# A change to a kernel

A Trainium2 kernel in raw Bass. Each change is traced through the code before it is run; then its result is given, and at the end why.

## The inputs

From the reference program:

~~~python
D_MODEL = 1024
BATCH = 1
SEQ = 256
DEPTH = 2
MEM_LEN = 256
MLA_HEADS = 8
MLA_NOPE_DIM = 64
MLA_ROPE_DIM = 32
MLA_V_DIM = 64
Q_LORA_RANK = 384
KV_LORA_RANK = 256
ROPE_THETA = 10000.0
DIL_HEADS = 8
DIL_HEAD_DIM = 64
DIL_PATTERNS = ((128, 1), (512, 4), (2048, 16))
N_BUCKETS = 32
MAX_DISTANCE = 2048
X_HEADS = 4
X_HEAD_DIM = D_MODEL // X_HEADS
D_FF = 4 * D_MODEL
Q_BLOCK = 128
EPS = 1e-6
MLA_WIDTH = MLA_HEADS * MLA_V_DIM
DIL_WIDTH = DIL_HEADS * DIL_HEAD_DIM
MIX_WIDTH = MLA_WIDTH + DIL_WIDTH
MLA_QK_DIM = MLA_NOPE_DIM + MLA_ROPE_DIM
IN_WIDTH = Q_LORA_RANK + KV_LORA_RANK + MLA_ROPE_DIM + 3 * DIL_WIDTH
DEPTH_2 = 1
D_MIX = D_MODEL
HEAD_DIM = 64
SG_WIDTH = D_MIX // 2
SG_GROUPS = SG_WIDTH // HEAD_DIM
SG_CHUNK = 128
NSA_WIDTH = D_MIX - SG_WIDTH
NSA_HEADS = NSA_WIDTH // HEAD_DIM
NSA_KV_HEADS = 2
NSA_GROUP = NSA_HEADS // NSA_KV_HEADS
KV_WIDTH = NSA_KV_HEADS * HEAD_DIM
N_BRANCH = 3
CMP_BLOCK = 32
CMP_STRIDE = 16
CMP_HIDDEN = 256
SLC_BLOCK = 64
def setup_inputs(seed=0):
    out = dict(first_inputs(seed))
    for name, value in second_inputs(seed + 1).items():
        if name != "x":
            out[name + "_2"] = value
    return out
def setup_inputs(seed=0):
    import zlib
    import numpy as np
    out = dict(_drawn_inputs(seed))
    spreads = {}
    factors = {'norm_mix_g_2': 2.695,
     'sg_ln_g_2': 8.0,
     'sg_ln_b_2': 8.0,
     'sg_b_2': 2.82,
     'q_norm_g_2': 8.0,
     'k_norm_g_2': 8.0,
     'cmp_b1_2': 8.0,
     'cmp_b2_2': 8.0,
     'mix_out_g_2': 3.217,
     'norm_mem_g_2': 8.0,
     'mem_kv_norm_g_2': 8.0,
     'mem_q_norm_g_2': 8.0,
     'mem_k_norm_g_2': 8.0,
     'norm_ffn_g_2': 7.173}
    for name, (base, spread) in spreads.items():
        noise = np.random.default_rng([zlib.crc32(name.encode()), seed]).standard_normal(out[name].shape)
        drawn = base * np.exp(spread * noise) if base else spread * noise
        out[name] = __import__('jax').numpy.asarray(drawn.astype(out[name].dtype))
    for name, factor in factors.items():
        out[name] = (out[name] * factor).astype(out[name].dtype)
    return out
~~~

## The kernel

This version passes the check below. Parts that the changes do not touch are left out, as marked.

~~~python
from contextlib import ExitStack
import numpy as np
import concourse.bass as bass
from concourse import mybir
F32 = mybir.dt.float32
F32R = mybir.dt.float32r
I32 = mybir.dt.int32
ALU = mybir.AluOpType
ACT = mybir.ActivationFunctionType
AX = mybir.AxisListType
P = 128
T = 256
# ... lines 13 to 16 left out
DEPTH = 2
# ... lines 18 to 33 left out
C_IDENT, C_SEL, C_BLOCK, C_CAUSAL = 0, 128, 256, 384
# ... lines 35 to 38 left out
C_END = 1228
def shape_constants():
    c = np.zeros((P, C_END), np.float32)
    p = np.arange(P)
    c[:, C_IDENT:C_IDENT + P] = np.eye(P)
    for m in range(64, P):
        for r in (64 + m % 32, 96 + m % 32):
            c[r, C_SEL + m] = 1.0
    c[:, C_BLOCK:C_BLOCK + P] = (p[:, None] // 64 == p[None, :] // 64)
    key = np.arange(T)
    c[:, C_CAUSAL:C_CAUSAL + T] = np.where(key[None, :] - P <= p[:, None], 0.0, NEG)
    d = 255 - np.arange(512)
    near = np.maximum(d, 0)
    large = 16 + (np.log(np.maximum(near, 1).astype(np.float32) / np.float32(16))
                  / np.float32(np.log(128.0)) * np.float32(16)).astype(np.int32)
    bucket = np.where(near < 16, near, np.minimum(large, 31))
    times = ((d >= 0) & (d <= 128)) * 1.0 + ((d >= 0) & (d % 4 == 0)) + ((d >= 0) & (d % 16 == 0))
    lnm = np.where(times > 0, np.log(np.maximum(times, 1.0)), NEG)
    for b in range(32):
        c[b, C_ONEHOT:C_ONEHOT + 512] = bucket == b
    c[32, C_ONEHOT:C_ONEHOT + 512] = lnm
    inv = (np.float32(10000.0) ** (-np.arange(16, dtype=np.float32) / np.float32(16))).astype(np.float32)
    c[:, C_COL] = inv[p % 16]
    cos, sin = (p >= 64) & (p < 96), p >= 96
    c[:, C_COL + 1] = np.where(cos, -1.0, 0.0)
    c[:, C_COL + 2] = np.where(sin, np.where(p < 112, -1.0, 1.0), 0.0)
    c[:, C_COL + 3] = np.where(sin, 0.0, np.pi / 2)
    c[:, C_COL + 4] = EPS
    c[:, C_COL + 5] = 64 * EPS
    c[:, C_COL + 6] = 128 * EPS
    c[:, C_COL + 7] = 4 * EPS
    c[:, C_PART:C_PART + 4] = p[:, None] // 32 == np.arange(4)[None, :]
    for i in range(TI):
        t = i * P + p
        n = np.arange(32)
        c[:, C_CMP + 32 * i:C_CMP + 32 * i + 32] = np.where(
            (n[None, :] < 15) & (16 * n[None, :] + 31 <= t[:, None]), 0.0, NEG)
    return c
N_MIX, N_MEM, N_KV, N_FFN, N_B1, N_MQ, N_MK, N_SGB, N_Q, N_K, N_B2, N_POS, N_ROWS = (
    0, 8, 16, 24, 32, 36, 37, 38, 46, 47, 50, 52, 84)
N_CMP = 15
GELU_A, GELU_B = 0.044715, (2 / np.pi) ** 0.5
PER = {
    "slab_used": 64, "stat_mm": 7, "kpe_mm": 1, "scores": 16, "p_turned": 16, "pv": 16, "o_turned": 8,
    "first_bank": 5,
    "sumsq": 12,
    "slab_hi": 64, "act_hi": 32, "square": 24, "root": 7, "c_square": 1, "c_hi": 5, "kpe": 1,
    "v_evac": 6, "probs": 16, "pt_a": 8, "xkv_evac": 8, "o_hi": 8, "a_evac": 12, "h_sq": 16,
    "slab_lo": 64, "act_lo": 32, "rstd": 7, "gains": 1, "g_next": 1, "rope_k": 1, "z_evac": 20, "c_norm": 2,
    "c_lo": 5, "biased": 12, "neg_max": 16, "pt_v": 8, "o_evac": 8, "rinv": 8, "o_lo": 8,
    "x_part": 12, "x_new": 24, "up_scaled": 16, "h_lo": 16,
}
CREDIT = ["slab_lo", "root", "a_evac", "up_scaled", "x_new"]
TE_ORDER = (
    [("pair", 0), ("stat", 0), ("slab", 2), ("slab", 3), ("slab", 4), ("slab", 5), ("stat", 1),
     ("slab", 6), ("kpe", 0), ("slab", 7)] + [("scores", u) for u in range(4)] + [("slab", 8), ("slab", 9),
     ("turn", 0), ("scores", 4), ("turn", 1), ("pv", 0), ("scores", 5), ("turn", 2), ("pv", 1), ("slab", 10),
     ("turn", 3), ("pv", 2), ("turn", 4), ("pv", 3), ("slab", 11), ("turn", 5), ("pv", 4), ("pv", 5)]
    + [("scores", u) for u in range(6, 10)] + [("slab", 12), ("ot", 0), ("ot", 1), ("slab", 13), ("slab", 14),
     ("slab", 15), ("turn", 6), ("scores", 10), ("turn", 7), ("pv", 6), ("scores", 11), ("turn", 8), ("pv", 7),
     ("slab", 16), ("turn", 9), ("pv", 8), ("turn", 10), ("pv", 9), ("slab", 17), ("turn", 11), ("pv", 10),
     ("pv", 11), ("slab", 18), ("ot", 2), ("ot", 3), ("slab", 19)]
    + [("slab", s) for s in range(20, 24)] + [("stat", 2), ("pair", 24), ("stat", 3), ("slab", 26),
     ("slab", 27)] + [("scores", u) for u in range(12, 16)] + [("turn", 12), ("turn", 13), ("pv", 12),
# ... lines 103 to 108 stand in the diff
     ("slab", 10), ("hs", 3)]
    + [("scores", u) for u in range(4)] + [("slab", 11), ("slab", 12), ("turn", 0), ("scores", 4), ("turn", 1),
     ("pv", 0), ("scores", 5), ("turn", 2), ("pv", 1), ("slab", 13), ("turn", 3), ("pv", 2), ("turn", 4), ("pv", 3),
     ("slab", 14), ("turn", 5), ("pv", 4), ("pv", 5)]
    + [("vturn", 0), ("cscores", 0), ("cscores", 1)] + [("mem", b) for b in range(4)]
    + [("scores", u) for u in range(6, 10)] + [("slab", 15), ("sgu", 0), ("sgu", 1), ("slab", 16), ("hs", 4), ("hs", 5),
     ("cturn", 0), ("cpv", 0), ("cpv", 1), ("turn", 6), ("scores", 10), ("turn", 7), ("pv", 6), ("scores", 11),
     ("turn", 8), ("pv", 7), ("slab", 17), ("turn", 9), ("pv", 8), ("turn", 10), ("pv", 9), ("turn", 11), ("pv", 10),
     ("pv", 11), ("slab", 18)] + [("ot", b) for b in range(4)]
    + [("slab", s) for s in range(19, 23)] + [("pair", 23), ("stat", 1), ("hs", 6), ("hs", 7)]
    + [("scores", u) for u in range(12, 16)] + [("turn", 12), ("turn", 13), ("pv", 12), ("turn", 14), ("pv", 13),
     ("turn", 15), ("pv", 14), ("pv", 15)] + [("ot", 4), ("ot", 5)]
    + [("slab", 25), ("slab", 26), ("pair", 27), ("stat", 2)] + [("slab", s) for s in range(29, 51)]
    + [("out", 0)] + [("slab", s) for s in range(51, 55)] + [("out", 1)] + [("slab", s) for s in range(55, 59)]
    + [("out", 2), ("out", 3)])
def slab_banks_2(s):
    if s < 5:
        return [(f"y{s}", "y_evac", s + 1)]
    if s in (5, 7):
        return [(f"ch{(s - 5) // 2}", "ch_rows", (s - 5) // 2 + 1)]
    if s in (6, 8):
        return []
    if s == 9:
        return [("gates", "gate_exp", 1)]
    if s == 10:
        return [("kc", "kc_evac", 3)]
    if s < 15:
        return [(f"g{s - 11}", "g_evac", s - 10)]
    if s < 17:
        return [(f"mk{s - 15}", "mk_evac", s - 14)]
    if s < 19:
        return [(f"mv{s - 17}", "mv_evac", s - 16)]
    if s < 23:
        return [(f"w{s - 19}", "w_evac", s - 18)]
    if s < 25:
        return [(f"mq{s - 23}", "mq_evac", s - 22)]
    if s < 27:
        return [(f"mo{b}", "w_evac", 5 + b) for b in (2 * (s - 25), 2 * (s - 25) + 1)]
    if s < 43:
        return [(f"up{s - 27}", "up_scaled", s - 26)]
    b, c = divmod(s - 43, 4)
    return [(f"down{b}", "w_evac", 9 + b)] if c == 0 else []
def bank_uses_2():
    uses = []
    for kind, n in TE_ORDER_2:
        if kind == "slab":
            uses += slab_banks_2(n)
        elif kind == "pair":
            uses += slab_banks_2(n) + slab_banks_2(n + 1)
        elif kind == "scores":
            uses.append((f"scores{n}", "biased" if n < 12 else "probs", n + 1))
        elif kind == "turn":
            uses.append((f"turn{n}", *pt_signal(n)))
        elif kind == "pv":
            b, opens, _ = o_bank_2(n)
            if opens:
                uses.append((f"o{b}", "o_evac", b + 1))
        elif kind == "cpv":
            uses.append((f"oc{n}", "b_part", n + 1))
        elif kind == "mem":
            uses.append((f"mem{n}", "act_lo", 10 + 2 * n))
        else:
            signal = {"stat": "root", "sgw": "sgw_evac", "hs": "hs_root", "vturn": "vblk", "cht": "ch_evac",
                      "cscores": "c_biased", "sgu": "sgu_evac", "cturn": "cturn_evac", "ot": "o_lo", "out": "out_evac"}[kind]
# ... lines 173 to 188 left out
def slab_banks(s):
# ... lines 190 to 197 left out
    if s == 11:
        return [("uk0", "z_evac", 14), ("uk1", "z_evac", 16), ("uv0", "v_evac", 5), ("uv1", "v_evac", 6)]
# ... lines 200 to 207 left out
def bank_uses():
    uses = []
    for kind, n in TE_ORDER:
        if kind == "slab":
            uses += slab_banks(n)
        elif kind == "pair":
# ... lines 214 to 218 left out
        elif kind == "scores":
            uses.append((f"scores{n}", "biased", n + 1) if n < 12 else (f"scores{n}", "probs", n + 1))
        elif kind == "turn":
            uses.append((f"turn{n}", *pt_signal(n)))
        elif kind == "ot":
            uses.append((f"ot{n}", "o_lo", n + 1))
# ... lines 225 to 243 left out
def build(nc, A, out):
    ctx = ExitStack()
    with ctx:
# ... lines 247 to 257 left out
        cst = sb("cst", [P, C_END])
# ... lines 259 to 298 left out
        i_load = {n: sem("i_" + n) for n in ("cst", "x", "mem", "gains", "pos", "relb", "rows", "skew", "toep", "gains_2",
                                         "ident", "first_gain")}
# ... lines 301 to 315 left out
        ident = cst[:, C_IDENT:C_IDENT + P]
        sel = cst[:, C_SEL:C_SEL + P]
        ones = sb("ones", [P, P])
        causal = cst[:, C_CAUSAL:C_CAUSAL + T]
        eps = cst[:, C_COL + 4:C_COL + 5]
# ... lines 321 to 392 left out
        def split_views(s, dst, src):
# ... lines 394 to 404 left out
            return [(d[:, :, x0:x1], r[:, :, y0:y1]) for (x0, x1), (y0, y1) in pieces]
# ... lines 406 to 420 left out
        def split_lo(dve, layer, s):
# ... lines 422 to 424 left out
            for (d, r), (h, _) in zip(pieces(sp, w_lo[:, slot(layer, s)], raw[:, s % RAW]),
# ... lines 426 to 428 left out
        USES = bank_uses()
        NU = len(USES)
# ... lines 431 to 435 left out
        def bank(use, layer=0):
            return banks[(INDEX_2 if second(layer) else INDEX)[use] % N_BANKS]
        def open_bank(pe, layer, use):
            n = (INDEX_2 if second(layer) else INDEX)[use] - N_BANKS
            if second(layer) and n >= 0:
                _, name, count = USES_2[n]
                if name in once:
                    pe.wait_ge(once[name], count)
                else:
                    pe.wait_ge(sig[name], value(name, DEPTH, count))
                return bank(use, layer)
            while USES[n % NU] is None:
                n -= N_BANKS
            _, name, count = USES[n % NU]
            pe.wait_ge(sig[name], value(name, layer, count - (PER[name] if n < 0 else 0)))
            return bank(use, layer)
# ... lines 452 to 458 left out
        def columns_slab(pe, layer, s, o, src_hi, src_lo, ready=None, first=True, last=True):
# ... lines 460 to 469 left out
        def slab_pair(pe, layer, s, names, ready):
            outs = [open_bank(pe, layer, name) for name in names]
# ... lines 472 to 531 left out
        gates = rope[:, 128:176].rearrange("p (i h b) -> p i h b", i=TI, b=3)
# ... lines 533 to 540 left out
        kc = flat(qk_dil)[:, 1792:1856].rearrange("p (v n) -> p v n", v=2)
# ... lines 542 to 547 left out
        def _(sp):
            for name in CREDIT:
                sp.sem_inc(sig[name], PER[name])
            sp.dma_start(ident, A["shape_constants"][:, C_IDENT:C_IDENT + P]).then_inc(i_load["ident"], 16)
            sp.dma_start(q_t[:, :, :].rearrange("p a b -> p (a b)").rearrange("p (i n) -> p i n", i=TI),
                         A["x"][0].rearrange("(i p) n -> p i n", p=P)).then_inc(i_load["x"], 16)
            sp.dma_start(k_t[:, :, :].rearrange("p a b -> p (a b)").rearrange("p (i n) -> p i n", i=TI),
                         A["mem"][0].rearrange("(i p) n -> p i n", p=P)).then_inc(i_load["mem"], 16)
# ... lines 556 to 582 left out
        def _(pool):
# ... lines 584 to 645 left out
        def _(act):
            act.dma_start(cst[:, P:C_END], A["shape_constants"][:, P:C_END]).then_inc(i_load["cst"], 16)
# ... lines 648 to 655 left out
            act.wait_ge(i_load["mem"], 16)
# ... lines 657 to 659 left out
            act.wait_ge(i_load["cst"], 16)
# ... lines 661 to 677 left out
            def root_of(layer, stat, use, width, d=D):
                act.wait_ge(sig["stat_mm"], value("stat_mm", layer, stat + 1))
                act.activation(root[:, 0:width], bank(use, layer)[:, 0:width], ACT.Sqrt, scale=1.0 / d, bias=eps)\
# ... lines 681 to 713 left out
            def turned_out(layer, u):
                act.wait_ge(sig["p_turned"], value("p_turned", layer, u + 1))
                if u >= PT_RING:
                    act.wait_ge(sig["pv"], value("pv", layer, u - PT_RING + 1))
                act.activation(p_t[:, u % PT_RING, :], bank(f"turn{u}", layer)[:, :], ACT.Copy)\
                    .then_inc(sig["pt_a"], 1)
            def o_part(layer, b, tile0, i):
                act.wait_ge(sig["o_turned"], value("o_turned", layer, b + 1))
                act.activation(o_hi[:, tile0:tile0 + 4, P * i:P * i + P],
                               bank(f"ot{b}", layer)[:, :].rearrange("p (a t) -> p a t", a=4), ACT.Copy)\
# ... lines 724 to 737 left out
            with act.Fori(0, DEPTH) as layer:
# ... lines 739 to 815 left out
                for u in range(12, 16):
                    exps(layer, u, 2, T, 32 + 2 * (u - 12), halves(bank(f"scores{u}")[:, :]))
# ... lines 818 to 839 left out
            def head_root(n, width, scale, bias):
                act.wait_ge(once["hs_mm"], n + 1)
                act.activation(head_sq[:, n % 2, 0:width], bank(f"hs{n}", DEPTH)[:, 0:width], ACT.Sqrt,
# ... lines 843 to 875 left out
            eps_64, eps_128, eps_4 = (cst[:, C_COL + c:C_COL + c + 1] for c in (5, 6, 7))
# ... lines 877 to 914 left out
            for i in range(TI):
                ins = act.activation(gates[:, i], bank("gates", DEPTH)[:, 24 * i:24 * i + 24].rearrange(
# ... lines 917 to 949 left out
            for k in range(8):
                act.wait_ge(once["mem_turned"], k // 2 + 1)
                act.activation(act_hi[:, k], bank(f"mem{k // 2}", DEPTH)[:, T * (k % 2):T * (k % 2) + T], ACT.Copy,
# ... lines 953 to 1001 left out
            for u in range(12, 16):
                exps(DEPTH, u, 2, T, 32 + 2 * (u - 12), halves(bank(f"scores{u}", DEPTH)[:, :]))
# ... lines 1004 to 1024 left out
        def _(dve):
# ... lines 1026 to 1030 left out
            dve.wait_ge(i_load["cst"], 16)
            dve.wait_ge(i_load["pos"], 16)
            col = cst[:, C_COL:C_COL + 8]
# ... lines 1034 to 1073 left out
            def scaled(layer, use, dst, scale, slab=None, cols=None):
                if slab is not None:
                    dve.wait_ge(sig["slab_used"], value("slab_used", layer, slab + 1))
                b = bank(use)[:, :]
                dve.scalar_tensor_tensor(dst, halves(b), scale, twice(rstd[:, 0:T]), ALU.mult, ALU.mult)\
                    .then_inc(sig["z_evac"], 1)
            def bias_and_max(layer, u):
                i, heads, kt = (unit_2 if second(layer) else unit)(u % 6)
                n, w, step = len(heads), P * kt, heads.step
                dve.wait_ge(sig["scores"], value("scores", layer, u + 1))
# ... lines 1084 to 1090 left out
                dve.tensor_tensor(dst, bank(f"scores{u}", layer)[:, :].rearrange("p (h k) -> p h k", k=w), table,
# ... lines 1092 to 1096 left out
            def turned_out(layer, u):
                dve.wait_ge(sig["p_turned"], value("p_turned", layer, u + 1))
                if u >= PT_RING:
                    dve.wait_ge(sig["pv"], value("pv", layer, u - PT_RING + 1))
                dve.tensor_copy(p_t[:, u % PT_RING, :], bank(f"turn{u}", layer)[:, :]).then_inc(sig["pt_v"], 1)
            def o_out(layer, b, u, col, n):
# ... lines 1103 to 1105 left out
                dve.wait_ge(sig["pv"], value("pv", layer, u + 1))
# ... lines 1107 to 1113 left out
            def o_rest(layer, b, tile0, i):
                dve.wait_ge(sig["o_hi"], value("o_hi", layer, b + 1))
                t = slice(P * i, P * i + P)
                dve.tensor_tensor(o_lo[:, tile0:tile0 + 4, t], bank(f"ot{b}", layer)[:, :].rearrange(
                    "p (a t) -> p a t", a=4), o_hi[:, tile0:tile0 + 4, t].bitcast(F32), ALU.subtract)\
                    .then_inc(sig["o_lo"], 1)
            def residual(layer, stat, norm, a_first, gain, next_first, next_gain, next_gains=g_cur):
                inverse_root(layer, stat, rstd[:, 0:T], root[:, 0:T])
                def over_norm(j):
                    dve.wait_ge(sig["a_evac"], value("a_evac", layer, a_first + j + 1))
                    pair = qk_dil[:, 2 * j:2 * j + 2, :]
                    dve.tensor_tensor(pair, pair, twice(rstd[:, 0:T]), ALU.mult).then_inc(sig["x_part"], 1)
# ... lines 1126 to 1167 left out
            with dve.Fori(0, DEPTH) as layer:
# ... lines 1169 to 1173 left out
                scaled(layer, "z0", latents[:, 0:2, :], 1.0, 0)
# ... lines 1175 to 1266 left out
                for u in range(12, 16):
                    dve.wait_ge(sig["scores"], value("scores", layer, u + 1))
                    c = 32 + 2 * (u - 12)
                    dve.tensor_reduce(neg_max[:, c:c + 2], halves(bank(f"scores{u}")[:, :]), AX.X, ALU.max,
# ... lines 1271 to 1320 left out
            def hidden(kind):
# ... lines 1322 to 1324 left out
                dve.tensor_tensor(x.rearrange("p (a n) -> p a n", a=2),
                                  bank(f"cht{kind}", DEPTH)[:, 0:60].rearrange("p (a n) -> p a n", a=2),
# ... lines 1327 to 1353 left out
            def attention_out(b):
# ... lines 1355 to 1360 left out
                then_next(dve.tensor_tensor(coef[:, n, i], gates[:, i, :, n], row_inv[:, c], ALU.mult))
                dve.wait_ge(sig["pv"], v2("pv", u + 1))
# ... lines 1363 to 1365 left out
            def update(b, after, n, done, count):
                dve.wait_ge(sig[done], v2(done, count))
                pair = x_t[:, 2 * b:2 * b + 2, :]
                dve.tensor_tensor(pair, halves(bank(after + str(b), DEPTH)[:, :]), pair, ALU.add)\
# ... lines 1370 to 1378 left out
            for v in range(2):
                for odd in range(2):
                    r = slice(64 * v, 64 * v + 64)
                    ins = dve.tensor_tensor(k_t[64 * odd:64 * odd + 64, 2 + v:5 + v:2, 0:T - odd],
                                            halves(bank("y0", DEPTH)[r, :])[:, :, odd:T],
# ... lines 1384 to 1423 left out
            kcb = bank("kc", DEPTH)
# ... lines 1425 to 1430 left out
            head_norms(3, [(kc[:, :, 0:N_CMP], kc_raw.rearrange("p (v n) -> p v n", v=2), N_K, 0, 30)], 30)
# ... lines 1432 to 1471 left out
            for v in range(2):
                ins = dve.tensor_tensor(c_v[:, v].rearrange("p (a d) -> p a d", a=4),
                                        bank("vturn0", DEPTH)[:, P * v:P * v + 64].unsqueeze(1).broadcast_to([P, 4, 64]),
                                        cst[:, C_PART:C_PART + 4].unsqueeze(2).broadcast_to([P, 4, 64]), ALU.mult)
            ins.then_inc(once["vblk"], 1)
            for v in range(2):
# ... lines 1478 to 1480 left out
                dve.tensor_tensor(c_p[:, v].rearrange("p (i j n) -> p i j n", i=TI, j=4),
                                  bank(f"cscores{v}", DEPTH)[:, 0:256].rearrange("p (i j n) -> p i j n", i=TI, j=4),
                                  cst[:, C_CMP:C_CMP + 64].rearrange("p (i n) -> p i n", i=TI).unsqueeze(2)
# ... lines 1484 to 1489 left out
            for k in range(8):
                dve.wait_ge(sig["act_hi"], v2("act_hi", 10 + k - k % 2))
                dve.scalar_tensor_tensor(act_lo[:, k], bank(f"mem{k // 2}", DEPTH)[:, T * (k % 2):T * (k % 2) + T],
# ... lines 1493 to 1503 left out
            for i in range(TI):
                ins = dve.tensor_tensor(coef[:, 0, i].rearrange("p (v j) -> p v j", v=2),
                                        gates[:, i, :, 0].rearrange("p (v j) -> p v j", v=2),
# ... lines 1507 to 1535 left out
            def memory_key_norms(n):
                pair = kx_t[:, 2 * n:2 * n + 2, :]
                head_norms(4 + n, [(pair, pair, N_MK, 0, 512)], 512)
# ... lines 1539 to 1568 left out
            for n in range(2):
                pair = q_t[:, 2 * n:2 * n + 2, :]
                head_norms(6 + n, [(pair, pair, N_MQ, 0, 512)], 512)
            for u in range(12, 16):
                dve.wait_ge(sig["scores"], v2("scores", u + 1))
                c = 32 + 2 * (u - 12)
                dve.tensor_reduce(neg_max[:, c:c + 2], halves(bank(f"scores{u}", DEPTH)[:, :]), AX.X, ALU.max,
                                  negate=True).then_inc(sig["neg_max"], 1)
            turned_out(DEPTH, 12)
            split_lo(dve, DEPTH, 26)
            turned_out(DEPTH, 14)
            split_lo(dve, DEPTH, 27)
            dve.wait_ge(once["b_sum"], 4)
            for i in range(TI):
                o_out(DEPTH, 4 + i, 13 + 2 * i, 32 + 4 * i, 4)
            for i in range(TI):
                o_rest(DEPTH, 4 + i, 0, i)
            for b in range(4):
                if b % 2 == 0:
                    update(b, "mo", 4, "first_bank", b // 2 + 1)
                else:
                    update(b, "mo", 4, "slab_used", 26 + b // 2)
                    split_lo(dve, DEPTH, 28 + b // 2)
                if b:
                    rests(b - 1, 24, N_FFN)
            rests(3, 24, N_FFN)
            inverse_root(DEPTH, 2, rstd[:, 0:T], root[:, 0:T])
            hidden_up(DEPTH, 28, 30)
            for b in range(4):
                for s in range(46 + 4 * b, min(50 + 4 * b, 59)):
                    split_lo(dve, DEPTH, s)
                update(b, "down", 8, "slab_used", 47 + 4 * b)
        @block.tensor
        def _(pe):
            def turn_rows(rows, first_bank):
                for b in range(4):
                    for k in range(2):
                        for i in range(TI):
                            ins = pe.transpose(banks[first_bank + b][:, T * k + P * i:T * k + P * i + P],
                                               rows[:, i, P * (2 * b + k):P * (2 * b + k) + P], ident)
                    ins.then_inc(i_turned, 1)
            pe.wait_ge(i_load["ident"], 16)
            pe.wait_ge(i_load["x"], 16)
            turn_rows(prologue_x, 0)
            pe.wait_ge(i_load["first_gain"], 16)
            for l in range(DEPTH):
                c = slice(P * (l + 1), P * (l + 2))
                ins = pe.transpose(banks[6][:, P * l:P * l + P], v_mla[:, 1, c], ident)
            ins.then_inc(i_turned, 1)
            pe.wait_ge(i_evac, 5)
            pe.wait_ge(i_scaled, TI)
            turn_rows(prologue_mem, 4)
            pe.wait_ge(i_load["gains"], 16 * 9)
            for l in range(DEPTH):
                ins = pe.transpose(banks[0][:, P * l:P * l + P], v_mla[:, 0, P * l:P * l + P], ident)
            ins.then_inc(i_turned, 1)
            pe.wait_ge(i_load["relb"], 16)
            pe.wait_ge(i_load["cst"], 16)
            pe.matmul(banks[1][0:HEADS, :], small[0:33, 0:HEADS], cst[0:33, C_ONEHOT:C_ONEHOT + 512],
                      start=True, stop=True).then_inc(i_turned, 1)
            pe.wait_ge(i_load["gains_2"], 16 * len(gain_rows_2(A)))
            pe.transpose(banks[2][:, 0:P], v_mla[:, 1, 0:P], ident).then_inc(i_turned, 1)
# ... lines 1631 to 1636 stand in the diff
                    pe.wait_ge(sig["c_square"], value("c_square", layer, 1))
                    for half, (k0, k1) in enumerate(((0, 3), (3, 5))):
                        for k in range(k0, k1):
                            ins = pe.matmul(b[:, T * half:T * half + T], ones[:, :], kx_t[:, k, :],
                                            start=k == k0, stop=k == k1 - 1)
                    ins.then_inc(sig["stat_mm"], 1)
                    return
                sum_tokens(layer, b, n - (n > 1), n == 0)
            def sum_tokens(layer, b, norm, both):
                pe.wait_ge(sig["sumsq"], value("sumsq", layer, 2 * norm + 2))
                parts = [(src, a) for src in (sumsq, sq_next) for a in range(2)]
                for n, (src, a) in enumerate(parts):
                    if n == 2:
                        pe.wait_ge(sig["square"], value("square", layer, 4 * norm + 4))
                    ins = pe.matmul(b[:, 0:T], ones[:, :], src[:, T * a:T * a + T], start=n == 0, stop=n == 3)
                if both:
                    for i in range(TI):
                        for n, (src, a) in enumerate(parts):
                            ins = pe.matmul(b[:, T + i:T + i + 1], src[:, T * a + P * i:T * a + P * i + P],
                                            ones[:, 0:1], start=n == 0, stop=n == 3)
                ins.then_inc(sig["stat_mm"], 1)
            def scores(layer, u):
                b = open_bank(pe, layer, f"scores{u}")
                if u < 12:
                    i, heads, kt = unit(u % 6)
                    if u == 0:
                        pe.wait_ge(sig["z_evac"], value("z_evac", layer, 8))
                    if u == 6:
                        pe.wait_ge(sig["z_evac"], value("z_evac", layer, 16))
                        pe.wait_ge(sig["kpe"], value("kpe", layer, 1))
                    w = P * kt
                    for n, h in enumerate(heads):
                        o = b[:, w * n:w * n + w]
                        t = slice(P * i, P * i + P)
                        if u < 6:
                            r = slice(64 * (h % 2), 64 * (h % 2) + 64)
                            ins = pe.matmul(o, qk_dil[r, h // 2, t], qk_dil[r, 4 + h // 2, 0:w], start=True, stop=True)
                        else:
                            ins = pe.matmul(o, q_t[:, h, t], k_t[:, h, 0:w], start=True, stop=True)
                else:
                    i, heads = x_unit(u - 12)
                    pe.wait_ge(sig["z_evac"], value("z_evac", layer, 20))
                    for n, h in enumerate(heads):
                        for c in range(2):
                            ins = pe.matmul(b[:, T * n:T * n + T], q_t[:, 2 * h + c, P * i:P * i + P],
                                            kx_t[:, 2 * h + c, :], start=c == 0, stop=c == 1)
                ins.then_inc(sig["scores"], 1)
            def turn(layer, u):
                b = open_bank(pe, layer, f"turn{u}")
                pe.wait_ge(sig["probs"], value("probs", layer, u + 1))
                for n in range(4):
                    ins = pe.transpose(b[:, P * n:P * n + P], probs[:, u % P_RING, P * n:P * n + P], ident)
                ins.then_inc(sig["p_turned"], 1)
            def pv(layer, u):
                n, opens, _ = o_bank(u)
                b = open_bank(pe, layer, f"o{n}") if opens else bank(f"o{n}")
                name, count = pt_signal(u)
                pe.wait_ge(sig[name], value(name, layer, count))
                pt = p_t[:, u % PT_RING, :]
                if u < 12:
                    i, heads, kt = unit(u % 6)
# ... lines 1698 to 1710 left out
                ins.then_inc(sig["pv"], 1)
            def turn_o(layer, n):
                b = open_bank(pe, layer, f"ot{n}")
                pe.wait_ge(sig["o_evac"], value("o_evac", layer, n + 1))
                for c in range(4):
                    ins = pe.transpose(b[:, P * c:P * c + P], o_tok[:, n % TI, P * c:P * c + P], ident)
                ins.then_inc(sig["o_turned"], 1)
            def slab(layer, s):
                names = [u for u, _, _ in slab_banks(s)]
                if s in (9, 10):
# ... lines 1721 to 1723 left out
                    for m in range(4):
                        if m % 2 == 0:
                            b = open_bank(pe, layer, names[m // 2])
# ... lines 1727 to 1734 left out
                elif s == 11:
                    pe.wait_ge(sig["slab_lo"], value("slab_lo", layer, s + 1))
                    pe.wait_ge(sig["c_lo"], value("c_lo", layer, 5))
                    wh = w_hi[:, slot(layer, s)].rearrange("p (a k n) -> p a k n", a=2, k=2)
                    wl = w_lo[:, slot(layer, s)].rearrange("p (a k n) -> p a k n", a=2, k=2)
                    for m in range(4):
                        if m % 2 == 0:
                            b = open_bank(pe, layer, names[m // 2])
                        o = b[:, T * (m % 2):T * (m % 2) + T]
                        for k in range(2):
                            c = slice(P * m, P * m + P)
                            ins = products3(pe, o, wh[:, 0, k, c], wl[:, 0, k, c], o_hi[:, 3 + k], o_lo[:, 3 + k],
                                            k == 0, k == 1)
                        if m % 2:
                            ins.then_inc(sig["first_bank"], 1)
                    for i in range(TI):
                        b = open_bank(pe, layer, names[2 + i])
                        t = slice(P * i, P * i + P)
                        for k in range(2):
                            ins = products3(pe, b[:, :], o_hi[:, 3 + k, t], o_lo[:, 3 + k, t], wh[:, 1, k], wl[:, 1, k],
                                            k == 0, k == 1)
                        ins.then_inc(sig["first_bank"] if i == 0 else sig["slab_used"], 1)
                elif s in (7, 8) or 16 <= s < 20:
                    rows_slab(pe, layer, s, open_bank(pe, layer, names[0]), act_hi, act_lo)
                elif s < 48:
                    b = open_bank(pe, layer, names[0])
                    wait = None
                    if s == 12:
                        def wait(k):
                            pe.wait_ge(sig["act_lo"], value("act_lo", layer, 8 + k + 1))
                    elif s in (20, 28):
                        pe.wait_ge(sig["o_lo"], value("o_lo", layer, 4 if s == 20 else 8))
                    from_o = 20 <= s < 24 or 28 <= s < 32
                    columns_slab(pe, layer, s, b, *((o_hi, o_lo) if from_o else (act_hi, act_lo)), ready=wait)
                else:
                    n, c = divmod(s - 48, 4)
                    b = open_bank(pe, layer, names[0]) if c == 0 else bank(f"down{n}")
                    if n == 0:
                        pe.wait_ge(sig["h_lo"], value("h_lo", layer, 4 * c + 4))
                    down_slab(layer, s, b, c)
            def down_slab(layer, s, b, c):
                pe.wait_ge(sig["slab_lo"], value("slab_lo", layer, s + 1))
                wh, wl = w_view(layer, s, 256)
                for m in range(2):
                    cs = slice(P * m, P * m + P)
                    for k in range(8):
                        ins = pe.matmul(b[:, T * m:T * m + T], wh[:, k, cs], h_hi[:, 8 * c + k],
                                        start=c == 0 and k == 0 and m == 0, stop=False, skip_group_check=True)
                        pe.matmul(b[:, T * m:T * m + T], wh[:, k, cs], h_lo[:, 8 * c + k],
                                  start=False, stop=False, skip_group_check=True)
                        ins = pe.matmul(b[:, T * m:T * m + T], wl[:, k, cs], h_hi[:, 8 * c + k],
                                        start=False, stop=c == 3 and k == 7, skip_group_check=True)
                ins.then_inc(sig["slab_used"], 1)
            def wh3(layer, s):
                return w_hi[:, slot(layer, s), 0:1536].rearrange("p (k n) -> p k n", k=3)
            def wl3(layer, s):
                return w_lo[:, slot(layer, s), 0:1536].rearrange("p (k n) -> p k n", k=3)
            def kpe(layer, _):
                b = open_bank(pe, layer, "kpe")
                pe.wait_ge(sig["z_evac"], value("z_evac", layer, 5))
                pe.matmul(b[:, 0:T], sel, latents[:, 5, :], start=True, stop=True).then_inc(sig["kpe_mm"], 1)
            def pair(layer, s):
                names = [slab_banks(s + n)[0][0] for n in range(2)]
                slab_pair(pe, layer, s, names, {0: 0, 24: 16, 32: 24}[s])
# ... lines 1799 to 1804 stand in the diff
                sum_tokens(DEPTH, b, n, n == 0)
            def head_sums(n):
                b = open_bank(pe, DEPTH, f"hs{n}")
                pe.wait_ge(once["hs_square"], n + 1)
                w = 30 if n == 3 else 512
                over = cst[:, C_BLOCK:C_BLOCK + P] if n < 4 else ones[:, :]
                pe.matmul(b[:, 0:w], over, head_sq[:, n % 2, 0:w], start=True, stop=True).then_inc(once["hs_mm"], 1)
            def turn_hidden(kind):
                b = open_bank(pe, DEPTH, f"cht{kind}")
                pe.wait_ge(once["ch_rows"], kind + 1)
                for m in range(2):
                    ins = pe.transpose(b[:, 30 * m:30 * m + 30], ch_rows[:, kind, P * m:P * m + P], ident[0:30, 0:30])
                ins.then_inc(once["ch_turned"], 1)
            def turn_token_weights(n):
                b = open_bank(pe, DEPTH, f"sgw{n}")
                pe.wait_ge(once["sgw_masked"], 1)
                for g in range(4):
                    ins = pe.transpose(b[:, P * g:P * g + P], sg_w[:, 4 * n + g], ident)
                ins.then_inc(once["sgw_turned"], 1)
            def turn_memory(n):
                b = open_bank(pe, DEPTH, f"mem{n}")
                pe.wait_ge(once["mem_scaled"], TI)
                for k in range(2):
                    for i in range(TI):
                        c = P * (2 * n + k)
                        ins = pe.transpose(b[:, T * k + P * i:T * k + P * i + P], mem_rows_2[:, i, c:c + P], ident)
                ins.then_inc(once["mem_turned"], 1)
            def turn_compressed_values(_):
                b = open_bank(pe, DEPTH, "vturn0")
                pe.wait_ge(once["kc_evac"], 3)
                for v in range(2):
                    ins = pe.transpose(b[:, P * v:P * v + P], c_z[:, v], ident)
                ins.then_inc(once["vturned"], 1)
            def compressed_scores(v):
                b = open_bank(pe, DEPTH, f"cscores{v}")
                pe.wait_ge(once["hs_done"], 4)
                r = slice(64 * v, 64 * v + 64)
                for i in range(TI):
                    for j in range(4):
                        c = 32 * (4 * i + j)
                        ins = pe.matmul(b[:, c:c + 32], q_t[r, j, P * i:P * i + P], kc[r, v], start=True, stop=True)
                ins.then_inc(once["c_scores"], 1)
            def turn_compressed(_):
                b = open_bank(pe, DEPTH, "cturn0")
                pe.wait_ge(once["c_exp"], 2)
                for v in range(2):
                    for i in range(TI):
                        c = P * (2 * v + i)
                        ins = pe.transpose(b[:, c:c + P], c_p[:, v, P * i:P * i + P], ident)
                ins.then_inc(once["c_turned"], 1)
            def compressed_pv(i):
                b = open_bank(pe, DEPTH, f"oc{i}")
                pe.wait_ge(once["cturn_evac"], 1)
                pe.wait_ge(once["vblk"], 1)
                for v in range(2):
                    ins = pe.matmul(b[:, T * v:T * v + T], c_pt[:, v, i], c_v[:, v], start=True, stop=True)
                ins.then_inc(once["c_pv"], 1)
            def spatial(i):
                b = open_bank(pe, DEPTH, f"sgu{i}")
                pe.wait_ge(once["ln_done"], 1)
                pe.wait_ge(once["sgw_evac"], 2)
                for g in range(8):
# ... lines 1867 to 1869 left out
            def scores_2(u):
                b = open_bank(pe, DEPTH, f"scores{u}")
# ... lines 1872 to 1886 left out
                ins.then_inc(sig["scores"], 1)
            def pv_2(u):
                n, opens, _ = o_bank_2(u)
                b = open_bank(pe, DEPTH, f"o{n}") if opens else bank(f"o{n}", DEPTH)
# ... lines 1891 to 1907 left out
                ins.then_inc(sig["pv"], 1)
            def turn_o_2(n):
                b = open_bank(pe, DEPTH, f"ot{n}")
# ... lines 1911 to 1916 left out
                for c in range(4):
                    ins = pe.transpose(b[:, P * c:P * c + P], src[:, P * c:P * c + P], ident)
                ins.then_inc(sig["o_turned"], 1)
            def turn_out(n):
                b = open_bank(pe, DEPTH, f"out{n}")
                pe.wait_ge(once["w_evac"], 9 + n)
                for i in range(TI):
                    for k in range(2):
                        c = T * i + P * k
                        ins = pe.transpose(b[:, c:c + P], x_t[:, 2 * n + k, P * i:P * i + P], ident)
                ins.then_inc(once["out_turned"], 1)
            def slab_2(s):
                names = [u for u, _, _ in slab_banks_2(s)]
                act_parts, o_parts = (act_hi, act_lo), (o_hi, o_lo)
                if s == 2:
                    b = open_bank(pe, DEPTH, names[0])
# ... lines 1933 to 1943 left out
                elif 5 <= s < 9:
                    kind, half = divmod(s - 5, 2)
                    b = open_bank(pe, DEPTH, names[0]) if half == 0 else bank(f"ch{kind}", DEPTH)
# ... lines 1947 to 1951 left out
                        ins = products3(pe, b[0:30, 0:256], cin_hi[:, at:at + 30], cin_lo[:, at:at + 30],
                                        wh[:, k], wl[:, k], half + k == 0, half == 1 and k == 7)
                    ins.then_inc(sig["slab_used"], 1)
                elif s == 10:
                    b = open_bank(pe, DEPTH, names[0])
                    pe.wait_ge(sig["slab_lo"], v2("slab_lo", s + 1))
                    pe.wait_ge(once["ch_lo"], 2)
                    wh = w_hi[:, slot(DEPTH, s), 0:512].rearrange("p (k n) -> p k n", n=P)
                    wl = w_lo[:, slot(DEPTH, s), 0:512].rearrange("p (k n) -> p k n", n=P)
                    for kind in range(2):
                        for k in range(2):
                            c = slice(60 * kind + 30 * k, 60 * kind + 30 * k + 30)
                            ins = products3(pe, b[:, 64 * kind:64 * kind + 30], wh[:, 2 * kind + k], wl[:, 2 * kind + k],
                                            ch_hi[:, c], ch_lo[:, c], k == 0, k == 1)
                    ins.then_inc(sig["slab_used"], 1)
                elif s == 9:
                    b = open_bank(pe, DEPTH, names[0])
                    pe.wait_ge(sig["slab_lo"], v2("slab_lo", s + 1))
                    wh = w_hi[:, slot(DEPTH, s), 0:192].rearrange("p (k n) -> p k n", n=24)
                    wl = w_lo[:, slot(DEPTH, s), 0:192].rearrange("p (k n) -> p k n", n=24)
                    for i in range(TI):
                        t = slice(P * i, P * i + P)
                        for k in range(8):
                            ins = products3(pe, b[:, 24 * i:24 * i + 24], act_hi[:, k, t], act_lo[:, k, t],
                                            wh[:, k], wl[:, k], k == 0, k == 7)
                    ins.then_inc(sig["slab_used"], 1)
                elif 11 <= s < 15 or 17 <= s < 19:
                    rows_slab(pe, DEPTH, s, open_bank(pe, DEPTH, names[0]), *act_parts)
                elif s in (25, 26):
                    wh, wl = w_view(DEPTH, s, 512)
                    pe.wait_ge(sig["slab_lo"], v2("slab_lo", s + 1))
                    pe.wait_ge(sig["o_lo"], v2("o_lo", 6))
                    for m in range(4):
                        if m % 2 == 0:
                            b = open_bank(pe, DEPTH, names[m // 2])
                        c = slice(P * m, P * m + P)
                        for k in range(4):
                            ins = products3(pe, b[:, T * (m % 2):T * (m % 2) + T], wh[:, k, c], wl[:, k, c],
                                            o_hi[:, k], o_lo[:, k], k == 0, k == 3)
                        if m % 2:
                            ins.then_inc(sig["first_bank" if m == 1 else "slab_used"], 1)
                elif s < 43:
                    wait = None
                    if s == 15:
                        def wait(k):
                            pe.wait_ge(sig["act_lo"], v2("act_lo", 8 + k + 1))
                    b = open_bank(pe, DEPTH, names[0])
                    if s == 19:
                        pe.wait_ge(sig["o_lo"], v2("o_lo", 4))
                    columns_slab(pe, DEPTH, s, b, *(o_parts if 19 <= s < 23 else act_parts), ready=wait)
                else:
                    n, c = divmod(s - 43, 4)
                    b = open_bank(pe, DEPTH, names[0]) if c == 0 else bank(f"down{n}", DEPTH)
                    if n == 0:
                        pe.wait_ge(sig["h_lo"], v2("h_lo", 4 * c + 4))
                    down_slab(DEPTH, s, b, c)
            def pair_2(s):
                names = [slab_banks_2(s + n)[0][0] for n in range(2)]
                slab_pair(pe, DEPTH, s, names, {0: 0, 23: 16, 27: 24}[s])
            steps_2 = {"slab": slab_2, "pair": pair_2, "stat": stat_2, "hs": head_sums, "sgw": turn_token_weights, "cht": turn_hidden, "mem": turn_memory,
                       "vturn": turn_compressed_values, "cscores": compressed_scores, "cturn": turn_compressed,
# ... lines 2013 to 2018 stand in the diff
    from concourse.bass_utils import run_bass_kernel_spmd
    nc = bacc.Bacc("TRN2", target_bir_lowering=False, num_devices=1)
    inputs["shape_constants"] = shape_constants()
    arrays, A = {}, {}
    for name, a in inputs.items():
        a = np.ascontiguousarray(a)
        arrays[f"in_{name}_dram"] = a
        A[name] = nc.dram_tensor(f"in_{name}_dram", a.shape, mybir.dt.from_np(a.dtype), kind="ExternalInput").ap()
    out = nc.dram_tensor("out_dram", (1, T, D), F32, kind="ExternalOutput").ap()
    build(nc, A, out)
    result = run_bass_kernel_spmd(nc, [arrays], core_ids=[0])
    return result.results[0]["out_dram"]
~~~

## The check

Each version is built for the chip and then run in the instruction-level simulator with its race detector on. The run must end, and the outputs must be finite and agree with the reference within bounds. A version can fail by a data race, a semaphore race, a deadlock, NaN or inf, wrong values, a read of memory that it has not written, or a refusal by the build. The simulator fills memory that was never written with NaN and refuses most reads of bytes that still belong to an earlier tile.

## Change 1, to the kernel above

~~~diff
--- before.py
+++ after.py
@@ -103,6 +103,14 @@
      ("turn", 14), ("pv", 13), ("turn", 15), ("pv", 14), ("pv", 15)] + [("ot", b) for b in range(4, 8)]
     + [("slab", s) for s in range(28, 32)] + [("stat", 4), ("pair", 32), ("stat", 5)]
     + [("slab", s) for s in range(34, 64)] + [("stat", 6)])
+WARM = {("turn", 0): ("turn0", 1), ("pv", 0): ("o0", 3), ("pv", 3): ("uk0", 1), ("pv", 5): ("scores6", 4),
+        ("slab", 16): ("xv0", 6), ("pv", 7): ("o2", 2), ("pv", 11): ("xv2", 3), ("pair", 24): ("xq0", 10),
+        ("pair", 32): ("up0", 10), ("pv", 12): ("o4", 3), ("ot", 5): ("ot5", 3), ("ot", 7): ("ot7", 1),
+        ("slab", 28): ("xo0", 3)}
+WARM_2 = {("hs", 1): ("hs1", 2), ("cht", 0): ("cht0", 3), ("slab", 9): ("gates", 10), ("slab", 10): ("kc", 4),
+          ("hs", 3): ("hs3", 3), ("slab", 11): ("g0", 2), ("pv", 1): ("scores5", 3), ("scores", 8): ("scores8", 6),
+          ("mem", 2): ("mem2", 2), ("ot", 2): ("ot2", 10), ("slab", 19): ("w0", 2), ("hs", 6): ("hs6", 6),
+          ("scores", 12): ("scores12", 14), ("ot", 4): ("ot4", 2), ("slab", 25): ("mo0", 2)}
 TE_ORDER_2 = (
     [("pair", 0), ("stat", 0), ("slab", 2), ("slab", 3), ("slab", 4), ("hs", 0), ("sgw", 0), ("sgw", 1),
      ("slab", 5), ("slab", 6), ("hs", 1), ("hs", 2), ("slab", 7), ("cht", 0), ("slab", 8), ("slab", 9), ("cht", 1),
@@ -1631,6 +1639,10 @@
             pe.wait_ge(i_evac, 8)
             pe.wait_ge(i_mem_evac, 4)
             pe.wait_ge(i_clear, 3)
+            def keep_clock(layer, use, n):
+                b = open_bank(pe, layer, use)
+                for _ in range(n):
+                    pe.matmul(b[:, 0:T], ident, cst[:, 0:T], start=True, stop=True)
             def stat(layer, n):
                 b = open_bank(pe, layer, f"stat{n}")
                 if n == 1:
@@ -1799,6 +1811,8 @@
             steps = {"slab": slab, "pair": pair, "stat": stat, "kpe": kpe, "scores": scores, "turn": turn, "pv": pv, "ot": turn_o}
             with pe.Fori(0, DEPTH) as layer:
                 for kind, n in TE_ORDER:
+                    if (kind, n) in WARM:
+                        keep_clock(layer, *WARM[kind, n])
                     steps[kind](layer, n)
             def stat_2(n):
                 b = open_bank(pe, DEPTH, f"stat{n}")
@@ -2013,6 +2027,8 @@
                        "cpv": compressed_pv, "sgu": spatial, "scores": scores_2, "pv": pv_2, "ot": turn_o_2,
                        "turn": lambda u: turn(DEPTH, u), "out": turn_out}
             for kind, n in TE_ORDER_2:
+                if (kind, n) in WARM_2:
+                    keep_clock(DEPTH, *WARM_2[kind, n])
                 steps_2[kind](n)
 def kernel(**inputs):
     from concourse import bacc
~~~

### Trace

1. The hunks in order.
   - Hunk 1 adds the tables `WARM` and `WARM_2`. Each maps a TensorE step to a PSUM use and a matmul count.
   - Hunk 2 adds `keep_clock`. It calls `open_bank(pe, layer, use)`, then issues n matmuls of `ident` against `cst[:, 0:T]` into `b[:, 0:T]`, with no semaphore increment.
   - Hunk 3 calls it before the matching steps of the looped layers, and hunk 4 does so in the second part with `DEPTH`.
   - No SBUF, semaphore or tag is added.

2. Are the operands legal and written? `ident` is `cst[:, 0:128]`, and `cst[:, 0:256]` is identity followed by `sel`. TensorE passes `pe.wait_ge(i_load["ident"], 16)` and `pe.wait_ge(i_load["cst"], 16)` in the prologue, and the two DMAs cover columns 0:128 and 128:1228. The output is 128 x 256 fp32, 1024 bytes, inside one 2 KiB bank. The stationary operand is 128 x 128. These are finite, legal reads, closed by the two waits.

3. What protects the written bank? `open_bank` waits for the release of the use 8 places back (`- N_BANKS`, taken as the 8 PSUM banks). It does not wait for any reader of the named use itself. A warm-up is therefore safe if the named use is not yet filled at that point. If it is already filled, the call passes at once and can overwrite live data. So each entry needs its place compared with its step.

4. `WARM`, entries where the step itself opens the use: (turn,0) turn0, (slab,16) xv0, (pair,24) xq0, (pair,32) up0, (ot,5) ot5, (ot,7) ot7, (slab,28) xo0. The names xv0, xq0, up0 and xo0 are in omitted lines but match their slabs. (pv,0) o0 and (pv,12) o4 are first units of their banks. The real matmuls or transposes follow on the same queue, and the skill's PSUM page has PSUM writes landing in issue order. Scratch content is then overwritten by a first matmul with start.

5. `WARM`, uses opened early.
   - (pv,3) names uk0, whose slab 11 comes right after. Going back from uk0, and taking o1 as opened by pv 2 and two banks for slab 10: turn4, o1, turn3, two banks, turn2, scores5, o0. The release of o0 needs `pv` of unit 1, already issued. If pv 2 does not open a bank, eight back is turn1, also issued.
   - (pv,5) names scores6. Eight back are turn5, uv1, uv0, uk1, uk0, turn4, then o1 or turn3, then turn3 or earlier. All of these have evacuations independent of pv 5 under the two-bank reading; `o_bank` itself is not printed.
   - (pv,11) names xv2. Back from it: turn11, xv1, turn10, o3, turn9, xv0, turn8, scores11. `biased` 12 needs only scores 11, already issued. No cycle appears.

6. (pv,7) names o2. Is o2 still empty there? The order is `("turn", 7), ("pv", 6), ("scores", 11), ("turn", 8), ("pv", 7)`. Turns ot0 and ot1 follow pv 5, and ot2 and ot3 follow pv 11, so units 0 to 5 feed o0 and o1, and unit 6 must open the next bank, o2. The body of `o_bank` is left out, but with 4 banks for 12 units, no other reading fits the `o_evac` count b + 1. Pv 6 has then put head outputs there, and the warm-up writes columns 0:256 with identity and sel values. With 64 columns per head, a unit starting at head 0 has results in that range. Pv 7 fills other heads' columns and does not restore them. `o_out` waits on `pv`, so on the natural grouping it copies the bank only after pv 7. This is likely a deterministic corruption of attention, ordered on TensorE's queue, so it yields wrong finite values rather than an exception.

7. `WARM_2`, entries at their own opening: hs1, cht0, gates, kc, hs3, g0, scores8, mem2, ot2, w0, hs6, scores12, ot4, mo0. For each, the step key and the use agree: (slab,19) gives w0, (slab,25) gives mo0, (slab,11) gives g0, and the others have the same kind and number. The early call repeats a bank wait that the step makes before its first matmul or transpose, so no new cycle forms. For kc, bits and data in 0:256 are renewed by the started groups that follow.

8. (pv,1) names scores5 in `WARM_2`. The order is `("turn", 1), ("pv", 0), ("scores", 5), ("turn", 2), ("pv", 1)`. `scores_2(5)` has therefore already filled the bank and incremented `scores` to 6 of this layer. Then come the turn2 transposes, then three matmuls into `b[:, 0:T]` of scores5's bank.

9. Who reads that bank? `bias_and_max` on VectorE does `dve.wait_ge(sig["scores"], value("scores", layer, u + 1))`, then a `tensor_tensor` from `bank(f"scores{u}", layer)`. This may start as soon as scores reaches 6 and signals `biased`. Does any wait on TensorE between scores 5 and the warm-up cover `biased` 6?
   - `open_bank` for turn2: counting back gives scores5, o0, turn1, scores4, turn0, g1, g0, scores3. Its wait is `biased` 4.
   - `turn` waits `probs` 3, which concerns unit 2.
   - `open_bank` for scores5 again waits for the use eight before scores5, passed earlier.
   
   None reaches `biased` 6, and none of these implies the read of unit 5 is over.

10. So TensorE writes and VectorE reads of the same bytes are unordered. If the write comes first, the score table is replaced by identity values. If they overlap, the skill's PSUM page describes a bank collision between two engines on one bank and quadrant, with wrong reads. The 256 columns span all four quadrants, so there is no escape by partition. Unlike step 6, this finding rests wholly on printed lines: the order table, `keep_clock`, `open_bank` and `bias_and_max`.

11. Weighing. The o2 overwrite would show only when outputs are compared, after the run ends. The scores5 overwrite is a missing order between TensorE and VectorE that a race detector reports during the run, in the second part. No deadlock or build refusal was found. The forecast is a data race on the scores5 PSUM bank, with wrong values from o2 as the next candidate.

Verdict before the run: it fails with a data race (chance of passing: 4 in 100).

### Result

The version failed with a data race.

~~~text
PsumBankConflict: PSUM bank conflict (core 0): DVE READ(bank4) and the earlier PE WRITE(bank4) both use PSUM bank 4, partitions 0-31, and nothing orders them: the earlier instruction is PE instruction #7329 and engine DVE is only synchronized with PE instructions through #7322.
Prior Instruction I-8676 :  PE Matmult out=[dt.float32@bank4_set:[[512, 128], [1, 256]]] in=[dt.float32@cst_set:[[1228, 128], [1, 256]], dt.float32@cst_set:[[1228, 128], [1, 128]]] start_tensor_calc=True stop_tensor_calc=True tile_size=(128, 128) tile_position=(0, 0) 
Current Instruction I-3397 : DVE TensorTensor wait:S[p_turned]>=34 out=[dt.float32@probs_set+512:[[2048, 128], [1, 512]]] in=[dt.float32@bank4_set:[[512, 128], [1, 512]], dt.float32@cst_set+384:[[1228, 128], [0, 2], [1, 256]]] op=AluOpType.add  update:S[biased]++1
~~~

## Trying a fix

Steps 8 to 10 found it: bank 4 holds scores5; #7329 fits the third warm-up matmul, #7322 the last of scores 5, with turn2's four transposes between. `p_turned>=34` is 2 * 16 + 2. Both warm-ups, including step 6's likely o2 overwrite, must precede their filling step.

~~~diff
--- before.py
+++ after.py
@@ -105,9 +105,9 @@
     + [("slab", s) for s in range(34, 64)] + [("stat", 6)])
 WARM = {("turn", 0): ("turn0", 1), ("pv", 0): ("o0", 3), ("pv", 3): ("uk0", 1), ("pv", 5): ("scores6", 4),
-        ("slab", 16): ("xv0", 6), ("pv", 7): ("o2", 2), ("pv", 11): ("xv2", 3), ("pair", 24): ("xq0", 10),
+        ("slab", 16): ("xv0", 6), ("pv", 6): ("o2", 2), ("pv", 11): ("xv2", 3), ("pair", 24): ("xq0", 10),
         ("pair", 32): ("up0", 10), ("pv", 12): ("o4", 3), ("ot", 5): ("ot5", 3), ("ot", 7): ("ot7", 1),
         ("slab", 28): ("xo0", 3)}
 WARM_2 = {("hs", 1): ("hs1", 2), ("cht", 0): ("cht0", 3), ("slab", 9): ("gates", 10), ("slab", 10): ("kc", 4),
-          ("hs", 3): ("hs3", 3), ("slab", 11): ("g0", 2), ("pv", 1): ("scores5", 3), ("scores", 8): ("scores8", 6),
+          ("hs", 3): ("hs3", 3), ("slab", 11): ("g0", 2), ("scores", 5): ("scores5", 3), ("scores", 8): ("scores8", 6),
           ("mem", 2): ("mem2", 2), ("ot", 2): ("ot2", 10), ("slab", 19): ("w0", 2), ("hs", 6): ("hs6", 6),
           ("scores", 12): ("scores12", 14), ("ot", 4): ("ot4", 2), ("slab", 25): ("mo0", 2)}
~~~

Before `("scores", 5)` the warm-up makes the same bank wait as that step, and VectorE reads only after the later `scores` increment, which follows the scratch writes on TensorE. Before `("pv", 6)` o2 likely holds no result yet. Both calls repeat waits already needed, so no new deadlock, count or space arises. What remains is a fault in warm-ups after scores 5 of the second part, which the stopped run may not have reached. Chance of passing: 91 in 100.

The patched version passed the check.

The pass confirms the scores5 repair; the patched version was not run on a chip. It cures the fault and keeps every warm-up and count, giving up only the places before pv 1 and pv 7. "must precede their filling step" is too strong for scores5: a warm-up after a wait for its reader, `biased` 6 of that layer, would not race either. The o2 move rests on the left-out `o_bank`, and no run tested it alone.

## Why change 1 failed

The deciding rule comes from the code: `open_bank(pe, layer, use)` waits for the use eight places back, never for a reader of the named use. The PSUM page also requires a guard per bank and quadrant.

Before the change, scores5 was filled once, by the step that opened it. The bank's next tenant waited for `biased`.

A chip would be harmed: a late read gets warm-up values in columns 0:256, and the PSUM page gives `PSUM_COLLISION` and wrong reads for overlap.

The trace in hindsight. The forecast before the run was right. Steps 8 to 10 decided it, and the recount holds: eight uses before turn2 is scores3, so the wait is `biased` 4, not 6.

Step 5 is too narrow in "needs only scores 11": a bias step also waits for `p_turned`, as the message shows for unit 5. Its "All of these have evacuations independent of pv 5" is false for o1, which on that reading takes the result of unit 5; the call waits only for the eighth use, turn3 when pv 2 opens o1.

Step 7 is false in "bits and data in 0:256 are renewed": slab 10 writes only columns 0:30 and 64:94 of kc, so the rest of 0:256 keeps warm-up values. Its "the others have the same kind and number" is also false for gates and kc, which slabs 9 and 10 open through `slab_banks_2`; the step and the use do agree there.

Step 10 is false in "the score table is replaced by identity values": only columns 0:256 of 512 change, and they receive identity and `sel`. Its "The 256 columns span all four quadrants" is false too: a quadrant is 32 partitions, and it is the 128 output partitions that span all four. Its "rests wholly on printed lines" goes too far: some lines of `bias_and_max` are left out, the `p_turned` wait that the message shows among them.

Steps 5 and 6 rested on the unprinted `o_bank`. The o2 overwrite is likely, but the failing run stopped at the race. The patched version warms o2 before pv 6, so its pass does not show what the old place would have done.

To carry over. When filler matmuls are put into a PSUM use through a helper that waits only for the bank's previous tenant, check in the issue order that the named use has not yet been filled; if it has, look for a wait on its reader, and ask whether later steps still need the data.
